# Two-layer trunk: window pooling, gated linear attention and grouped mixture-of-experts

A Trainium2 kernel in Tile, and a series of changes to it. Each change is traced through the code, then its result is given.

The kernel keeps its working data in sixteen SBUF slots of 3072 fp32 columns and reuses column ranges through `part`, so one range serves several stages in turn. Layer 0 mixes tokens over windows and layer 1 uses gated linear attention; after each, `route` picks two experts per token and `moe` walks 64 experts, gathering token rows, transposing them, multiplying by streamed weights and adding the results to DRAM. Work for the next stage is queued as `steps` and `units` and issued among the experts' instructions by `after` and `filler`. The framework records every access to a tile and inserts the semaphore waits that keep overlapping accesses in traced order, save where `declare_no_dep` drops one. `manual_schedule` fixes the order on TensorE, and `add_manual_dep` adds a few further edges.

## The inputs

The reference program's inputs, by name, type and shape:

~~~text
x: float32 [1, 1024, 1024]
c: float32 [1, 1024]
norm_gain: float32 [2, 2, 1024]
w_mod: float32 [2, 1024, 6144]
b_mod: float32 [2, 6144]
pool_w: float32 [1, 4, 256, 256]
pool_b: float32 [1, 1024]
pool_scale: float32 [1, 1024]
gla_w_in: float32 [1, 1024, 3088]
gla_w_gate: float32 [1, 16, 512]
gla_b_gate: float32 [1, 512]
gla_norm_g: float32 [1, 256]
gla_w_out: float32 [1, 1024, 1024]
moe_w_group: float32 [2, 1024, 8]
moe_b_group: float32 [2, 8]
moe_w_expert: float32 [2, 1024, 64]
moe_b_expert: float32 [2, 64]
moe_w_in: float32 [2, 64, 1024, 768]
moe_w_out: float32 [2, 64, 384, 1024]
final_norm_g: float32 [1024]
~~~

## The kernel

This version passes the check below. Parts that the changes do not touch are left out, as marked.

~~~python
from contextlib import ExitStack
import concourse.bass as bass
import concourse.tile as tile
from concourse import mybir
from concourse._compat import with_exitstack
F32 = mybir.dt.float32
I32 = mybir.dt.int32
BF16 = mybir.dt.bfloat16
F16 = mybir.dt.float16
AF = mybir.ActivationFunctionType
OP = mybir.AluOpType
AX = mybir.AxisListType
ET = mybir.EngineType
SEQ, D = 1024, 1024
NT = 8
KC = 8
NE = 64
DFF = 384
WINDOWS = (2, 4, 8, 16)
H = 4
EPS = 1e-6
BIG = 1 << 20
DEEP = 2
RING0 = (0, 1, 8, 9, 10, 11)
RING1 = (2, 3, 7, 12, 13, 9, 8, 10, 4, 11, 0, 1, 6, 5)
GW = (2, 3, 4, 5, 6, 7, 13, 14)
GS = (12, 2, 3, 4, 5, 6, 7, 13)
EXPONENT = 0x7F800000
DATA_SYNC = mybir.DependencyInfo(mybir.DependencyClass.Sync, mybir.DependencyReason.DATA)
COUNT_REASON = "the count of one expert's tokens lies between 0 and the sequence's length"
@with_exitstack
def trunk_kernel(ctx, tc, x_in, c_in, norm_gain, w_mod, b_mod, pool_w, pool_b, pool_scale,
# ... lines 33 to 36 left out
    V, S, T, G, SP = nc.vector, nc.scalar, nc.tensor, nc.gpsimd, nc.sync
    slots = ctx.enter_context(tc.tile_pool(name="slots", bufs=1))
    const = ctx.enter_context(tc.tile_pool(name="const", bufs=1))
    psum = ctx.enter_context(tc.tile_pool(name="psum", bufs=8, space=bass.MemoryType.PSUM))
    dram = ctx.enter_context(tc.tile_pool(name="dram", bufs=1, space=bass.MemoryType.DRAM))
    A = [slots.tile([128, 3072], F32, name=f"slot{i}") for i in range(16)]
    h_d = dram.tile([SEQ, D], F32, name="h_d")
    x_d = [dram.tile([SEQ, D], F32, name=f"x{i}_d") for i in range(2)]
    qk_d = dram.tile([SEQ, 1024], F32, name="qk_d")
    v_d = dram.tile([SEQ, 1024], F32, name="v_d")
    r_d = dram.tile([SEQ, 1024], F32, name="r_d")
    z_d = dram.tile([SEQ, 16], F32, name="z_d")
    def part(slot, kb, n):
        a = int(kb * 256)
        return A[slot][:, a:a + n]
    def ps():
        return psum.tile([128, 512], F32, name="ps")
    kept = const.tile([128, 4056], F32, name="kept")
    taken = [0]
    def cv(n):
        taken[0] += n
        return kept[:, taken[0] - n:taken[0]]
    X = [part(12 + t // 3, 4 * (t % 3), 1024) for t in range(NT)]
# ... lines 60 to 88 left out
    XG = [XGt[:, i, :] for i in range(4)] + [part(15, 7 + 2 * i, 512) for i in range(2)] \
        + [part(14, 2 * i, 512) for i in range(6)]
    L = XGt.rearrange("p a b -> p (a b)")[:, 0:576].rearrange("p (t f) -> p t f", t=NT)
# ... lines 92 to 124 left out
    def mod_load(l, i, slot):
        return SP.dma_start(A[slot].rearrange("p (k f) -> p k f", k=KC),
                     w_mod[l, :, i * 384:(i + 1) * 384].rearrange("(k p) f -> p k f", p=128))
    def mod_use(l, i, slot, buf, cs=cs):
        W = A[slot].rearrange("p (k f) -> p k f", k=KC)
# ... lines 130 to 142 left out
    def mod_scale(l, s):
        V.scalar_tensor_tensor(modA[:, l, s, :], mod[:, l, 24 * s + 8:24 * s + 16], 1.0,
                               C1[:, 96 + (2 * l + s) * 8:96 + (2 * l + s) * 8 + 8], op0=OP.add, op1=OP.mult)
    def sec(l, s):
        return mod[:, l, 8 * s:8 * s + 8]
    def row(col, half, diag):
        d = diag.rearrange("p (a b) -> p a b", a=4)
        V.tensor_tensor(d, ident[:, None, :].to_broadcast([128, 4, 128]),
                        col[:, 4 * half:4 * half + 4, None].to_broadcast([128, 4, 128]), op=OP.mult)
        return diag
    def row_psum(col, half, diag):
        d = row(col, half, diag)
        p = ps()
        T.matmul(p, ones, d, start=True, stop=True)
        return p
    def gate2_rows(l, dg):
        p = ps()
        for half in range(2):
            d = row(sec(l, 5), half, dg[half])
            T.matmul(p[half * 64:half * 64 + 64, :], ones[:, 0:64], d, start=True, stop=True)
        S.copy(G2, p)
    def rstd_of(ssq, dst, n):
        S.activation(dst, ssq, AF.Sqrt, bias=eps, scale=1.0 / n)
        V.reciprocal(dst, dst)
    def xn_tile(t, l, xn, scr, k):
        S.activation(scr, X[t], AF.Square, accum_out=stat[:, k, t:t + 1])
        rstd_of(stat[:, k, t:t + 1], stat[:, k, t:t + 1], D)
        V.tensor_scalar(xn, X[t], stat[:, k, t:t + 1], None, op0=OP.mult)
# ... lines 171 to 184 left out
    def route_tile(t, l, xn, scr, hT, wr, L, brow):
        xn_tile(t, l, xn, scr, 1 + 2 * l)
        route_turn(t, l, xn, hT)
        route_logits(t, hT, wr, L, brow)
    def route_turn(t, l, xn, hT):
        G.dma_start(h_d[t * 128:(t + 1) * 128, :], xn)
        hv = hT.rearrange("p (k n) -> p k n", k=KC)
        turn_tile(l, 1, xn, lambda kc: hv[:, kc, :])
    def route_logits(t, hT, wr, L, brow):
        hv = hT.rearrange("p (k n) -> p k n", k=KC)
        p = ps()
        for kc in range(KC):
            T.matmul(p[:, 0:72], hv[:, kc, :], wr[:, kc, :], start=kc == 0, stop=kc == KC - 1)
        V.tensor_tensor(L[:, t, :], p[:, 0:72], brow, op=OP.add)
    def load_router(l, wr, brow, q=G):
        q.dma_start(wr[:, :, 0:8], moe_w_group[l].rearrange("(k p) g -> p k g", p=128))
        q.dma_start(wr[:, :, 8:72], moe_w_expert[l].rearrange("(k p) g -> p k g", p=128))
        b = bass.AP
        for src, lo, n in ((moe_b_group[l], 0, 8), (moe_b_expert[l], 8, 64)):
            q.dma_start(brow[:, lo:lo + n], b(tensor=src.tensor, offset=src.offset, ap=[[0, 128], [1, n]]))
# ... lines 205 to 207 left out
    def x_away(t):
        ins = G.indirect_dma_start(out=x_d[0], out_offset=bass.IndirectOffsetOnAxis(ap=so[:, t:t + 1], axis=0),
                                   in_=X[t], in_offset=None).ins
        for m in moved:
            tc.declare_no_dep(ins, m.name, reason="each token has a row of its own")
        moved.append(ins)
    b88 = [128, 8, 8]
    def over(a, shape):
        return a[:, :, None].to_broadcast(shape)
    def as16(a):
        return a.bitcast(BF16)
    def route_consts(area):
        ones_b, trim = as16(area("ones", 64)), as16(area("trim", 64))
        V.memset(ones_b, 1.0)
        V.tensor_tensor(trim, slot_no, pno.to_broadcast([128, 128]), op=OP.is_le)
        V.tensor_scalar(trim, trim, -1.0, None, op0=OP.mult)
        return ones_b, trim
    def route(l, lo, hi, area, consts, carry=None, acc=None):
        ones_b, trim = consts
        n, c, ts = hi - lo, 3 - l, slice(lo, hi)
        b3, b4, bt = [128, n, 8], [128, n, 8, 8], [128, n, NE]
        def sm(i):
            return area(f"sm{i}", 8 * n).rearrange("p (t e) -> p t e", t=n)
        def one(i):
            return rt[:, i, ts]
        def tge(a):
            return a.rearrange("p (t g e) -> p t g e", t=n, g=8)
        def te(a):
            return a.rearrange("p (t e) -> p t e", t=n)
        def first_max(src, mx, hot, tmp, idx):
            V.tensor_reduce(mx, src, axis=AX.X, op=OP.max)
            V.tensor_tensor(tmp, src, over(mx, b3), op=OP.is_ge)
            V.tensor_tensor(tmp, tmp, rev8[:, None, :].to_broadcast(b3), op=OP.mult)
            V.tensor_reduce(idx, tmp, axis=AX.X, op=OP.max)
            V.tensor_tensor(hot, tmp, over(idx, b3), op=OP.is_equal)
# ... lines 243 to 249 left out
        def total(hot, w, sums):
            for i in range(-1 if lo else 0, n):
                T.matmul(sums, ones_b, carry if i < 0 else hot[:, i * w:(i + 1) * w],
                         start=i <= 0 and not (lo and i == 0), stop=i == n - 1)
        oh = [area(f"oh{k}", 64 * n) for k in range(2)]
        ohs = as16(area("ohs", 32 * n))
        tmp = area("tmp", 64 * n)
        R = [area(f"R{k}", 64 * c * n).rearrange("p (t c e) -> p t c e", t=n, c=c) for k in range(2)]
# ... lines 258 to 261 left out
        pk, ek, wt = ([f(k)[:, ts] for k in range(2)] for f in (pos, eid, wk))
        ohg, mt, ls, ls2, o1, o2, ex = (sm(i) for i in range(7))
        first_max(gl, mg, ohg, mt, g0)
        ohn = ohg
        if l == 0:
            hg = as16(area("hg", 32))
            big, t1, ohn = sm(8), sm(9), sm(10)
            cg, key, off, rk = (sm(11)[:, i, :] for i in range(4))
            V.tensor_copy(hg.rearrange("p (t g) -> p t g", t=NT), ohg)
            p, pc = ps(), ps()
# ... lines 272 to 281 left out
            V.tensor_reduce(off[0:1, :], pv, axis=AX.X, op=OP.add)
            V.tensor_scalar(cnt_i[:, NE + 16:NE + 24], off[0:1, :], 8.0, None, op0=OP.mult)
            V.tensor_tensor(big, big, cg[:, None, :].to_broadcast(b88), op=OP.mult)
            V.tensor_reduce(off, big, axis=AX.X, op=OP.add)
# ... lines 286 to 292 left out
            V.tensor_scalar(place, place, float(-BIG), None, op0=OP.add)
        else:
            V.tensor_scalar(g0, g0, -1.0, 8.0, op0=OP.mult, op1=OP.add)
            V.tensor_copy(place_, tok_)
# ... lines 297 to 302 left out
        for k, o in enumerate((o1, o2)):
            V.tensor_tensor(tge(oh[k]), ohn[:, :, :, None].to_broadcast(b4), o[:, :, None, :].to_broadcast(b4), op=OP.mult)
        V.tensor_tensor(ohs, oh[0], oh[1], op=OP.add)
        if hi < NT:
            with nc.allow_low_precision("a sum of at most eight ones"):
                V.tensor_reduce(carry, te(ohs).rearrange("p t e -> p e t"), axis=AX.X, op=OP.add)
        yield
        rank, pc = ps()[:, 0:64 * n], ps()
        before(ohs, 64, rank)
        if hi == NT:
            total(ohs, 64, pc[:, 0:64])
        for k in range(2):
            V.tensor_tensor(R[k][:, :, 0, :], te(oh[k]), over(tok_, bt), op=OP.mult)
# ... lines 316 to 327 left out
        def index(j, p):
            if hi < NT:
                V.tensor_scalar(acc[j][:, 0:64], p, 2.0, gcol, op0=OP.mult, op1=OP.add)
            elif acc:
                V.scalar_tensor_tensor(ig[:, j, :], p, 2.0, acc[j][:, 0:64], op0=OP.mult, op1=OP.add)
            else:
                V.tensor_scalar(ig[:, j, :], p, 2.0, gcol, op0=OP.mult, op1=OP.add)
        def rest_of(j, p):
# ... lines 336 to 340 left out
            elif acc:
                V.tensor_tensor(wsl[:, j, :], p, acc[j][:, 64:128], op=OP.add)
            else:
                V.tensor_copy(wsl[:, j, :], p)
        def weights():
# ... lines 346 to 360 left out
        def all_of(j, p):
            index(j, p[:, 0:64])
            rest_of(j, p[:, 64:64 * c])
        if hi < NT:
# ... lines 365 to 369 left out
            yield
        else:
            tables(0, 0, 1, lambda p: index(0, p[:, 0:64]))
            V.tensor_copy(cnt_i[:, 0:NE], pc[0:1, 0:NE])
            V.tensor_reduce(cnt_i[:, NE:NE + 8], pc[0:1, 0:NE].rearrange("p (g e) -> p g e", g=8), axis=AX.X, op=OP.max)
            V.tensor_reduce(cnt_i[:, NE + 8:NE + 9], pc[0:1, 0:NE], axis=AX.X, op=OP.max)
            yield
            weights()
# ... lines 378 to 382 left out
    def slots_of(dst, at, lo):
        b = [128, at.shape[1], 64]
        V.tensor_tensor(dst.rearrange("p (t s) -> p t s", s=64), over(at, b), slot_no[:, None, lo:lo + 64].to_broadcast(b),
                        op=OP.is_equal)
    hv = h_d.rearrange("t (g d) -> (t g) d", g=2)
    yv = [y.rearrange("t (g d) -> (t g) d", g=2) for y in x_d]
    def expert_load(win, wout, sl):
        behind.clear()
        for j in range(3):
            third_load(win, wout, j, sl)
    behind = []
    def queued(ins):
        if len(behind) >= DEEP:
            tc.add_manual_dep(ins.ins, behind[-DEEP].name, DATA_SYNC, reason="loads leave room for gathers")
        behind.append(ins.ins)
        return ins
    def third_load(win, wout, j, sl):
        if j < 2:
            src = win.rearrange("(k p) f -> p k f", p=128)
            return [queued(SP.dma_start(A[sl[j]].rearrange("p (k f) -> p k f", k=4), src[:, 4 * j:4 * j + 4]))]
        o = A[sl[2]].rearrange("p (k f) -> p k f", k=3)
        return [queued(SP.dma_start(o[:, 0:2, :], wout.rearrange("(g r) d -> r g d", r=192)[0:128])),
                SP.dma_start(o[0:64, 2, :], wout[128:192]),
                SP.dma_start(o[64:128, 2, :], wout[320:384])]
    def gather(idx, i):
        return G.indirect_dma_start(out=XG[i], out_offset=None, in_=hv,
                                    in_offset=bass.IndirectOffsetOnAxis(ap=idx, axis=0),
                                    bounds_check=2 * SEQ - 1, oob_is_err=False).ins
    mark = []
    def expert_in(l, i, g):
        xT = part(15, 2 * i, 512).rearrange("p (c g t) -> p c g t", c=4, g=2)
        pp = [ps(), ps()]
        for cc in range(4):
            T.transpose(pp[cc % 2][:, cc // 2 * 128:cc // 2 * 128 + 128], XG[g][:, cc * 128:(cc + 1) * 128], ident)
        for cc in range(4):
            pv = pp[cc % 2][:, cc // 2 * 128:cc // 2 * 128 + 128].rearrange("p (g t) -> p g t", g=2)
            for g in range(2):
                kc = 4 * g + cc
                sc, sh = modA[:, l, 1, kc:kc + 1], sec(l, 3)[:, kc:kc + 1]
                if cc % 2:
                    S.activation(xT[:, cc, g, :], pv[:, g, :], AF.Identity, bias=sh, scale=sc)
                else:
                    V.tensor_scalar(xT[:, cc, g, :], pv[:, g, :], sc, sh, op0=OP.mult, op1=OP.add)
    def expert_out(l, i, sl, w, sidx, y, between=None, fill=lambda n: None):
        xT = part(15, 2 * i, 512).rearrange("p (c g t) -> p c g t", c=4, g=2)
        o = A[sl[2]].rearrange("p (k f) -> p k f", k=3)
        p1 = ps()
        n = 0
        for g in range(2):
            for cc in range(4):
                W = A[sl[g]].rearrange("p (k u f) -> p k u f", k=4, u=2)[:, cc]
# ... lines 434 to 442 left out
        S.activation(hh, p1[:, 0:192], AF.Silu)
        mark[:] = [V.tensor_tensor(hh, hh, p1[:, 192:384], op=OP.mult).ins]
        p3 = ps()
        T.transpose(p3[:, 0:128], hh[:, 0:128], ident)
        for g in range(2):
            s = slice(g * 64, g * 64 + 64)
            T.matmul(p3[s, 128:192], hh[s, 128:192], ident[s, s], start=True, stop=True)
        mark.append(S.copy(hT, p3[:, 0:192]).ins)
        fill(2)
        p2 = ps()
# ... lines 453 to 460 left out
        while moved:
            tc.add_manual_dep(ins, moved.pop().name, DATA_SYNC, reason="it adds to what they wrote")
    def moe(l, ring, mb, ob, load, na, filler=None, before=None, after=None):
        nr = len(ring)
        to = ig if l else isc
        pool_only = (ET.Pool,)
        def slots_at(e):
            return [ring[(3 * e + j) % nr] for j in range(3)]
        def count(e, engines):
            return nc.values_load(cnt_i[0:1, e:e + 1], engines=engines, min_val=0, max_val=SEQ,
                                  skip_runtime_bounds_check_because=COUNT_REASON)
        def main(e):
            return mb[e % len(mb)]
        def more(e):
            return ob[e % len(ob)]
        def ahead(e):
            if e < NE:
                with tc.If(count(e, pool_only) > 64):
                    gather(ig[:, 1, e:e + 1], more(e))
        for e in range(na):
            ahead(e)
        expert_in(l, 0, main(0))
        for e in range(NE):
            i = e % 2
            sl = slots_at(e)
            def between():
                if e + 1 < NE:
                    expert_in(l, 1 - i, main(e + 1))
            if before:
                before(e)
            if e + 2 < NE:
                gather(ig[:, 0, e + 2:e + 3], main(e + 2))
            expert_out(l, i, sl, wsl[:, 0, e:e + 1], to[:, 0, e:e + 1], main(e), between,
                       (lambda n: filler(e, n)) if filler else (lambda n: None))
            if after:
                after(e)
            ahead(e + na)
            with tc.If(count(e, (ET.Pool, ET.Activation, ET.PE, ET.DVE)) > 64):
                expert_in(l, i, more(e))
                expert_out(l, i, sl, wsl[:, 1, e:e + 1], to[:, 1, e:e + 1], more(e))
            for s in range(nr + 3 * e, min(nr + 3 * e + 3, 3 * NE)):
                load(s // 3, s % 3, slots_at(s // 3))
    def rest(l, lo, hi, flag, src, sl, bufs):
        bi, bg = bufs
        base, en = ov[:, 0:1], ov[:, 1:2]
        pb, R, w = ov[:, 2:10], ov[:, 10:34], ov[:, 34:35]
        Rv = R.rearrange("p (t w) -> p t w", w=3)
        Sl = A[sl[0]][:, 0:512]
        nmax = nc.values_load(flag, min_val=0, max_val=SEQ, skip_runtime_bounds_check_because=COUNT_REASON)
        with tc.If(nmax > 128):
            V.memset(en, float(lo))
            with tc.For_i(lo, hi, 1) as e:
                n = nc.values_load(cnt_i[0:1, bass.ds(e, 1)], min_val=0, max_val=SEQ,
                                   skip_runtime_bounds_check_because=COUNT_REASON)
                with tc.If(n > 128):
                    V.memset(base, 128.0)
                    with tc.For_i(128, n, 64) as it:
                        p = ps()
                        m = 0
                        for k in range(2):
                            V.tensor_scalar(pb, pos(k), base, None, op0=OP.subtract)
                            slots_of(Sl, pb, 0)
                            V.tensor_scalar(pb, eid(k), en, None, op0=OP.is_equal)
                            for c, a in enumerate((tokno, place, wk(k))):
                                V.tensor_tensor(Rv[:, :, c], pb, a, op=OP.mult)
                            for t in range(NT):
                                for g in range(2):
                                    T.matmul(p[64 * g:64 * g + 64, 0:3], Sl[:, t * 64:(t + 1) * 64], Rv[:, t, :],
                                             start=m == 0, stop=m == 15)
                                m += 1
                        V.tensor_scalar(ovi, p[:, 0:2], 2.0, gcol, op0=OP.mult, op1=OP.add)
                        V.tensor_copy(w, p[:, 2:3])
                        gather(ovi[:, 0:1], bg)
                        expert_in(l, bi, bg)
                        expert_load(*src(e), sl)
                        expert_out(l, bi, sl, w, ovi[:, 1:2], bg)
                        V.tensor_scalar(base, base, 64.0, None, op0=OP.add)
                V.tensor_scalar(en, en, 1.0, None, op0=OP.add)
    def dump(name, at=None):
        if dbg and name in dbg:
            for t in range(NT):
                SP.dma_start(dbg[name][t * 128:(t + 1) * 128, :], X[t])
# ... lines 543 to 554 left out
    SP.dma_start(wz, gla_w_in[0][:, 3072:3088].rearrange("(k p) f -> p k f", p=128))
    V.memset(XGt, 0.0)
    V.memset(part(15, 7, 1024), 0.0)
    m01 = part(15, 6, 128)
    rw = part(15, 6.5, 128)
    band = [part(1, 8 + g, 128) for g in range(4)]
    prev = [part(1, 8.5 + g, 128) for g in range(4)]
    first = [part(15, 8 + 0.5 * g, 128) for g in range(4)]
    for g, w in enumerate(WINDOWS):
        V.tensor_scalar(m01, dm, 0.0, None, op0=OP.is_ge)
        V.scalar_tensor_tensor(m01, dm, float(w), m01, op0=OP.is_lt, op1=OP.mult)
        V.scalar_tensor_tensor(band[g], m01, 1.0 / w, ident, op0=OP.mult, op1=OP.subtract)
        V.tensor_scalar(rw, slot_no, 1.0, float(w), op0=OP.add, op1=OP.min)
        V.reciprocal(rw, rw)
        V.tensor_tensor(m01, m01, rw, op=OP.mult)
        V.tensor_tensor(first[g], m01, ident, op=OP.subtract)
        V.tensor_scalar(prev[g], dm, float(w - 128), 1.0 / w, op0=OP.is_lt, op1=OP.mult)
    todo = [(0, i) for i in range(2, 16)] + [(1, i) for i in range(8)]
    def mods(lo, hi):
        for n in range(lo, hi):
            mod_use(*todo[n], ring[n % 6], mbuf[n % 2])
            if n + 6 < len(todo):
                mod_load(*todo[n + 6], ring[n % 6])
            else:
                gw_load(GW.index(ring[n % 6]))
    def gw_load(k):
        SP.dma_start(A[GW[k]], gla_w_in[0, k * 128:(k + 1) * 128, 0:3072])
# ... lines 582 to 640 left out
    mod_scale(1, 0)
    at0 = dict(oh0=(9, 0), oh1=(9, 2), ohs=(9, 4), tmp=(9, 6), hg=(9, 8),
               ones=(9, 8.5), trim=(9, 8.75), S00=(10, 0), S01=(10, 2), S10=(10, 4), S11=(10, 6), R0=(11, 0), R1=(11, 6),
               **{f"sm{i}": (10, 8 + 0.25 * i) for i in range(12)})
    def area0(name, n):
        return part(*at0[name], n)
    def urgent(r):
        with tc.high_priority():
            next(r)
            next(r)
        next(r)
# ... lines 652 to 655 left out
    def load0(e, j, sl):
        r = e // 8
        if r not in regs:
            regs[r] = nc.values_load(cnt_i[0:1, NE + 16 + r:NE + 17 + r], engines=(ET.SP,), min_val=0, max_val=56,
                                     skip_runtime_bounds_check_because="eight times the number of a group")
        d = bass.ds(regs[r] + e % 8, 1)
        third_load(moe_w_in[0, d].rearrange("o k f -> (o k) f"), moe_w_out[0, d].rearrange("o k f -> (o k) f"), j, sl)
    for s in range(3):
        load0(0, s, RING0[0:3])
    with tc.issue_after(last):
        for s in range(3):
            load0(1, s, RING0[3:6])
# ... lines 668 to 672 left out
    stg = [part(14, 8, 512), part(14, 10, 512)]
    units, steps = [], []
    fetched, normed, turned = [], [], []
    def power(dst, src):
        V.tensor_scalar(dst, src, 1e-30, None, op0=OP.max)
        V.tensor_scalar(dst.bitcast(I32), dst.bitcast(I32), EXPONENT, None, op0=OP.bitwise_and)
    def halves(kc):
        return A[GS[kc]].bitcast(F16).rearrange("p (c b f) -> p b c f", b=2, c=6)
    def split_gw(kc):
        W, Wh, g = A[GW[kc]], halves(kc), gmax[:, kc:kc + 1]
        def top(j):
            V.tensor_reduce(gtmp[:, j:j + 1], W[:, j * 1024:(j + 1) * 1024], axis=AX.X, op=OP.max,
                            apply_absolute_value=True)
        def both():
            V.tensor_reduce(g, gtmp[:, 0:3], axis=AX.X, op=OP.max)
            power(g, g)
            V.reciprocal(ginv[:, kc:kc + 1], g)
        def parts(j):
            hi, lo = (Wh[:, b, 2 * j:2 * j + 2, :] for b in range(2))
            w = W[:, j * 1024:(j + 1) * 1024].rearrange("p (c f) -> p c f", c=2)
            S.activation(hi, w, AF.Copy, scale=ginv[:, kc:kc + 1])
            V.scalar_tensor_tensor(lo, w, ginv[:, kc:kc + 1], hi, op0=OP.mult, op1=OP.subtract)
        for j in range(3):
            steps.append(lambda j=j: top(j))
        steps.append(both)
        for j in range(3):
            steps.append(lambda j=j: parts(j))
    def scale_gw():
        V.tensor_tensor(gmul, modA[:, 1, 0, :], gmax, op=OP.mult)
        V.tensor_tensor(gadd, sec(1, 0), gmax, op=OP.mult)
        b, c8 = small8[:, 0:8], small8[:, 8:16]
        V.tensor_scalar(b, gmul, float(D) ** 0.5, None, op0=OP.mult)
        V.scalar_tensor_tensor(b, b, -1.0, b, op0=OP.mult, op1=OP.max)
        V.scalar_tensor_tensor(c8, gadd, -1.0, gadd, op0=OP.mult, op1=OP.max)
        V.tensor_tensor(b, b, c8, op=OP.add)
        V.tensor_reduce(gout, b, axis=AX.X, op=OP.max)
        p = ps()
        T.transpose(p[0:1, 0:128], gout, ident)
        V.tensor_reduce(gtmp[0:1, 0:1], p[0:1, 0:128], axis=AX.X, op=OP.max)
        p = ps()
        T.matmul(p[:, 0:1], ones[0:1, :], gtmp[0:1, 0:1], start=True, stop=True)
        V.tensor_copy(gout, p[:, 0:1])
        power(gout, gout)
        V.tensor_scalar(gout, gout, 2.0 ** -14, None, op0=OP.mult)
        V.reciprocal(gtmp[:, 0:1], gout)
        V.tensor_scalar(gmul, gmul, gtmp[:, 0:1], None, op0=OP.mult)
        V.tensor_scalar(gadd, gadd, gtmp[:, 0:1], None, op0=OP.mult)
        V.tensor_tensor(wz, wz, ginv[:, :, None].to_broadcast([128, KC, 16]), op=OP.mult)
    def prep_dma(j):
        js = slice(j * 128, j * 128 + 128)
        return G.dma_start(xs, x_d[0][js, :]).ins
# ... lines 724 to 738 left out
    def piece(j, b):
        js = slice(j * 128, j * 128 + 128)
        if b == 6:
            def small():
                p = ps()
                for kc in range(KC):
                    T.matmul(p[:, 0:16], xsv[:, kc, :], wz[:, kc, :], start=kc == 0, stop=kc == KC - 1)
                V.tensor_scalar(zst[:, j % 2, :], p[:, 0:16], gout, None, op0=OP.mult)
                G.dma_start(z_d[js, :], zst[:, j % 2, :])
            units.append(small)
            return
        bank = []
        def one(kc):
            if kc == 0:
                bank.append(ps())
            p = bank[0]
            W = halves(kc)[:, :, b, :]
            for i, (m, n) in enumerate(((0, 0), (1, 0), (0, 1))):
                T.matmul(p, hP[:, m, kc, :], W[:, n, :], start=kc + i == 0, stop=kc == KC - 1 and i == 2)
            if kc == KC - 1:
                S.activation(stg[b % 2], p, AF.Copy, scale=gout)
                G.dma_start((qk_d, v_d, r_d)[b // 2][js, b % 2 * 512:b % 2 * 512 + 512], stg[b % 2])
        for kc in range(KC):
            units.append(lambda kc=kc: one(kc))
    def run_units(n):
        while n > 0 and units:
            units.pop(0)()
            n -= 1
    def filler(e, n):
        if e < NE - 1:
            run_units(min(n, len(units) - 14) if e > NE - 6 else n)
    def after(e):
        if e < 2:
            gw_load(e + 6)
        with tc.issue_after(mark[0]), tc.issue_after(mark[1]):
            for step in steps[:4]:
                step()
        if 0 < len(steps) <= 4:
            scale_gw()
            turned.append(e)
        del steps[:4]
        if len(normed) == len(turned) > 0 and len(units) <= 6:
            run_units(len(units))
            prep_out(len(turned) - 1)
            turned.append(e)
        if len(fetched) > len(normed) and e > fetched[-1]:
            prep_norm(len(normed))
            normed.append(e)
    def before(e):
        j = len(fetched)
        if turned and e >= 8 * j + 8 and j == len(turned) - 1 and e > turned[-1] + 1:
            prep_dma(j)
            fetched.append(e)
    wo = [part((0, 1, 11)[k // 3], 4 * (k % 3), 1024) for k in range(KC)]
    def load_wo():
        for kc in range(KC):
            SP.dma_start(wo[kc], gla_w_out[0, kc * 128:(kc + 1) * 128, :])
    late = XGt[:, 2:4, :].rearrange("p a b -> p (a b)")
    wtop, top3 = late[:, 816:824], late[:, 824:827]
    wmul, wout, opow, oout = late[:, 827:828], late[:, 828:829], late[:, 829:837], late[:, 837:845]
    woh = [w.bitcast(F16).rearrange("p (b f) -> p b f", b=2) for w in [part(10, 8, 1024)] + wo[:-1]]
    def top_wo():
        for kc in range(KC):
            V.tensor_reduce(wtop[:, kc:kc + 1], wo[kc], axis=AX.X, op=OP.max, apply_absolute_value=True)
        for i, a in enumerate((wtop, C2[:, 28:30], sec(1, 2))):
            V.tensor_reduce(top3[:, i:i + 1], a, axis=AX.X, op=OP.max, apply_absolute_value=True)
    def scale_wo():
        p = ps()
        for i in range(3):
            T.transpose(p[0:1, i * 128:(i + 1) * 128], top3[:, i:i + 1], ident)
        V.tensor_reduce(top3[0:1, :], p[0:1, 0:384].rearrange("p (a b) -> p a b", a=3), axis=AX.X, op=OP.max)
        power(top3[0:1, :], top3[0:1, :])
        V.tensor_tensor(top3[0:1, 0:1], top3[0:1, 0:1], top3[0:1, 1:2], op=OP.mult)
        V.tensor_tensor(top3[0:1, 0:1], top3[0:1, 0:1], top3[0:1, 2:3], op=OP.mult)
        p = ps()
        T.matmul(p[:, 0:1], ones[0:1, :], top3[0:1, 0:1], start=True, stop=True)
        V.tensor_scalar(wout, p[:, 0:1], 2.0 ** -12, None, op0=OP.mult)
        V.reciprocal(wmul, wout)
        V.tensor_scalar(wout, wout, 2.0 ** -10, None, op0=OP.mult)
        V.tensor_scalar(wtop, sec(1, 2), wmul, None, op0=OP.mult)
        dg = [part(8, 4, 512), part(8, 6, 512)]
        for half in range(2):
            S.copy(XGt[:, half, :], row_psum(wtop, half, dg[half]))
        for kc in range(KC):
            w, g = wo[kc], C2[:, 28 + kc % 2:29 + kc % 2]
            (G if kc % 2 else V).tensor_tensor(w, w, XGt[:, 0:2, :].rearrange("p a b -> p (a b)"), op=OP.mult)
            S.activation(woh[kc][:, 0], w, AF.Copy, scale=g)
            ins = V.scalar_tensor_tensor(woh[kc][:, 1], w, g, woh[kc][:, 0], op0=OP.mult, op1=OP.subtract)
        return ins
    def mod_sum(i, slot):
        W = A[slot].rearrange("p (k f) -> p k f", k=KC)
        buf = W[:, 0, :]
        V.tensor_scalar(buf, W[:, 0, :], ccol[:, 0:1], None, op0=OP.mult)
        for k in range(1, KC):
            V.scalar_tensor_tensor(buf, W[:, k, :], ccol[:, k:k + 1], buf, op0=OP.mult, op1=OP.add)
        def columns():
            p = ps()
            for j in range(3):
                T.matmul(p[:, j:j + 1], buf[:, j * 128:(j + 1) * 128], ones[:, 0:1], start=True, stop=True)
            V.tensor_add(mod[:, 1, 3 * i:3 * i + 3], p[:, 0:3], C1[:, 48 + 3 * i:51 + 3 * i])
        return columns
    def rest0():
        for r in range(NT):
            def src(e):
                g = nc.values_load(cnt_i[0:1, NE + 16 + r:NE + 17 + r], engines=(ET.SP,), min_val=0, max_val=56,
                                   skip_runtime_bounds_check_because="eight times the number of a group")
                d = bass.ds(g + (e - 8 * r), 1)
                return moe_w_in[0, d].rearrange("o k f -> (o k) f"), moe_w_out[0, d].rearrange("o k f -> (o k) f")
            rest(0, 8 * r, 8 * r + 8, cnt_i[0:1, NE + r:NE + r + 1], src, (0, 1, 11), (0, 4))
        for j in range(NT):
            prep_dma(j)
            prep_norm(j)
            prep_out(j)
            run_units(len(units))
    for kc in range(KC):
        split_gw(kc)
    with tc.manual_schedule(engines={ET.PE}):
        moe(0, RING0, (0, 1, 2, 3), (4, 5), load0, 1, filler, before, after)
    with tc.manual_schedule(engines={ET.PE}):
        load_wo()
        top_wo()
        first = prep_dma(7)
        for i, slot in ((8, 9), (9, 10), (10, 8)):
            ins = mod_load(1, i, slot).ins
            tc.add_manual_dep(ins, first.name, DATA_SYNC, reason="what is needed sooner goes first")
            first = ins
        assert len(turned) == 8, (fetched, turned)
        prep_norm(7)
        run_units(len(units))
        with tc.high_priority():
            ins = prep_out(7)
        run_units(17)
        with tc.issue_after(ins):
            sums = [mod_sum(8, 9), mod_sum(9, 10), mod_sum(10, 8)]
        kept_units = units[:]
        units.clear()
        with tc.If(nc.values_load(cnt_i[0:1, NE + 8:NE + 9], min_val=0, max_val=SEQ,
                                  skip_runtime_bounds_check_because=COUNT_REASON) > 128):
            rest0()
            load_wo()
        units += kept_units
        for columns in sums:
            columns()
        ins = scale_wo().ins
        tc.add_manual_dep(mod_load(1, 11, 9).ins, ins.name, DATA_SYNC, reason="the branch would wait for a load before it")
    qk_t = [part(8, 0, 1024), part(8, 8, 1024)]
    v_t = [part(8, 4, 1024), part(6, 4, 1024)]
    r_t = [part(14, 4, 1024), part(14, 8, 1024)]
    X[:] = [(part(5, 8, 1024), part(6, 8, 1024), part(14, 0, 1024))[t % 3] for t in range(NT)]
    St = part(6, 0, 1024).rearrange("p (h v) -> p h v", h=H)
    T1, T2, T3, T4 = (part(10, 2 * i, 512) for i in range(4))
    AT = [part(11, 4 + 2 * i, 512).rearrange("p (h n) -> p h n", h=H) for i in range(2)]
    QK = []
    for b, s in enumerate((15, 4)):
        QK.append(dict(
            qe=part(s, 0, 512).rearrange("p (h u n) -> p h u n", u=2, n=64),
            ke=part(s, 2, 512).rearrange("p (h u n) -> p h u n", u=2, n=64),
            kd=part(s, 4, 512).rearrange("p (h u n) -> p h u n", u=2, n=64),
            q2=part(s, 6, 256).rearrange("p (h n) -> p h n", n=64),
            kA=part(s, 7, 256).rearrange("p (h n) -> p h n", n=64)))
    oT = part(15, 8, 1024).bitcast(F16).rearrange("p (b k n) -> p b k n", b=2, k=KC)
    kdT = part(4, 8, 512).rearrange("p (h n) -> p h n", h=H)
    zT = part(11, 11.5, 128)
    zall = late[:, 0:128].rearrange("p (t f) -> p t f", t=NT)
    orst = late[:, 128:160].rearrange("p (t h) -> p t h", h=H)
    dec = [late[:, 160 + 4 * b:164 + 4 * b] for b in range(2)]
    wrv = late[:, 168:744].rearrange("p (k f) -> p k f", k=KC)
    brow = late[:, 744:816]
    rmask = G2
    sq = part(11, 10.5, 256)
    xnb, hTb = part(5, 0, 1024), part(5, 4, 1024)
    V.memset(rmask, 1.0)
    V.memset(rmask.rearrange("p (c n) -> p c n", n=64)[:, :, 0:1], 0.0)
    for a in AT:
        V.memset(a, 0.0)
    causal = part(11, 10, 128).bitcast(I32)
    V.tensor_tensor(causal, slot_no, pno.to_broadcast([128, 128]), op=OP.is_ge)
    V.memset(zT[0:32, :], 1.0)
    def gl_load(t):
        o = bass.IndirectOffsetOnAxis(ap=so[:, t:t + 1], axis=0)
        G.indirect_dma_start(out=zall[:, t, :], out_offset=None, in_=z_d, in_offset=o)
        G.indirect_dma_start(out=qk_t[t % 2], out_offset=None, in_=qk_d, in_offset=o)
    def gl_load2(t):
        o = bass.IndirectOffsetOnAxis(ap=so[:, t:t + 1], axis=0)
        G.indirect_dma_start(out=v_t[t % 2], out_offset=None, in_=v_d, in_offset=o)
        ins = G.indirect_dma_start(out=r_t[t % 2], out_offset=None, in_=r_d, in_offset=o)
        G.indirect_dma_start(out=X[t], out_offset=None, in_=x_d[0], in_offset=o)
        if dbg:
            SP.dma_start(dbg["x1"][t * 128:(t + 1) * 128, :], X[t])
        return ins.ins
    flat = "p h u n -> p (h u n)"
    def gl_z(t):
        pz = ps()
        T.transpose(pz[0:16, 0:128], zall[:, t, :], ident)
        V.tensor_copy(zT[0:16, :], pz[0:16, 0:128])
    def gl_gate(t):
# ... lines 935 to 944 left out
        S.activation(T1, pu, AF.Abs)
        V.tensor_scalar(T2, pu, 0.0, None, op0=OP.min)
        S.activation(T1, T1, AF.Exp, scale=-1.0)
        S.activation(T1, T1, AF.Ln, bias=1.0)
# ... lines 949 to 967 left out
    def gl_scores(t):
        q = QK[t % 2]
        a = AT[t % 2]
        p = ps()
        pv = p.rearrange("p (h n) -> p h n", h=H)
# ... lines 973 to 986 left out
    def gl_mix(t):
        q = QK[t % 2]
        v = v_t[t % 2].rearrange("p (h f) -> p h f", h=H)
        r = r_t[t % 2].rearrange("p (h f) -> p h f", h=H)
        a = AT[t % 2]
        S.activation(r, r, AF.Silu)
        pw, po_ = opow[:, t:t + 1], oout[:, t:t + 1]
# ... lines 994 to 1005 left out
        if t < NT - 1:
            for b in range(2):
# ... lines 1008 to 1010 left out
                if t:
                    for i in range(2):
                        h = 2 * b + i
                        V.scalar_tensor_tensor(St[:, h, :], St[:, h, :], dec[t % 2][:, h:h + 1],
                                               pu[:, i * 256:(i + 1) * 256], op0=OP.mult, op1=OP.add)
                else:
                    V.tensor_copy(St[:, 2 * b:2 * b + 2, :].rearrange("p h v -> p (h v)"), pu)
        rs = orst[:, t, :]
# ... lines 1019 to 1035 left out
    def gl_out(t, half):
        p = ps()
        for kc in range(KC):
            for i, (m, n) in enumerate(((0, 0), (1, 0), (0, 1))):
                T.matmul(p, oT[:, m, kc, :], woh[kc][:, n, half * 512:(half + 1) * 512],
                         start=kc + i == 0, stop=kc == KC - 1 and i == 2)
        x = X[t][:, half * 512:(half + 1) * 512]
        V.scalar_tensor_tensor(x, p, oout[:, t:t + 1], x, op0=OP.mult, op1=OP.add)
# ... lines 1044 to 1047 left out
    gl_load(1)
    with tc.manual_schedule(engines={ET.PE}):
        gl_z(0)
        run_units(11)
        gl_gate(0)
        gl_z(1)
        run_units(10)
        gl_gate(1)
        run_units(len(units))
    pulled = [gl_load2(0), gl_load2(1)]
    def load1(e, j, sl):
        return third_load(moe_w_in[1, e], moe_w_out[1, e], j, sl)
    def fill1(lo, hi):
        for s in range(lo, hi):
            load1(s // 3, s % 3, [RING1[(s // 3 * 3 + j) % len(RING1)] for j in range(3)])
    for i in range(4):
        pulled.append(mod_load(1, 12 + i, RING1[i]).ins)
        tc.add_manual_dep(pulled[-1], pulled[-2].name, DATA_SYNC, reason="what is needed sooner goes first")
    xg_flat = XGt.rearrange("p a b -> p (a b)")
    at1 = dict(R0=(14, 0), R1=(14, 3), tmp=(14, 6), oh0=(15, 0), oh1=(15, 1.5), S00=(15, 3), S01=(15, 4.5), S10=(15, 6),
               ohs=(11, 4), **{f"sm{i}": (4, 10 + 0.1875 * i) for i in range(7)})
    at2 = dict(R0=(14, 9.5), R1=(14, 10.5), S00=(14, 7.5), S01=(14, 8), S10=(14, 8.5), S11=(14, 9),
               oh0=(15, 0), oh1=(15, 0.5), tmp=(15, 1), ohs=(15, 1.5), **{f"sm{i}": (15, 2 + 0.0625 * i) for i in range(7)})
    def area1(name, n):
        return dict(ones=C1[:, 0:64], trim=C1[:, 64:128], S11=xg_flat[:, 576:960])[name] if name not in at1 \
            else part(*at1[name], n)
    def area2(name, n):
        return part(*at2[name], n)
    held = dict(carry=as16(ov[:, 0:32]), acc=[wz_, isc_])
    with tc.manual_schedule(engines={ET.PE}):
        for t in range(NT + 2):
            for i in ((0, 1) if t == 0 else (t,) if 1 < t < NT else ()):
                gl_scores(i)
                if t == 0:
                    gl_mix(i)
            if t == 3:
                for columns in sums:
                    columns()
                fill1(0, 6)
# ... lines 1087 to 1125 left out
                next(r_a)
            if t < NT:
                gl_turn(t)
            if t + 2 < NT:
                gl_load(t + 2)
                gl_load2(t + 2)
    with tc.manual_schedule(engines={ET.PE}):
        with tc.high_priority():
            next(r_b)
        next(r_a)
        next(r_a)
        with tc.high_priority():
            next(r_b)
        next(r_b)
    fill1(6, 14)
    gather(ig[:, 0, 0:1], 0)
    gather(ig[:, 0, 1:2], 1)
    G.memset(XGt[:, 2:4, :], 0.0)
    G.memset(part(15, 7, 1024), 0.0)
    with tc.manual_schedule(engines={ET.PE}):
        moe(1, RING1, (0, 1, 2, 3), (4, 5, 6, 7, 8, 9, 10, 11), load1, 4)
    rest(1, 0, NE, cnt_i[0:1, NE + 8:NE + 9],
         lambda e: tuple(w[1, bass.ds(e, 1)].rearrange("o k f -> (o k) f") for w in (moe_w_in, moe_w_out)),
         RING1[0:3], (0, 4))
    fg = part(6, 0, 1024)
    dg = [part(6, 4, 512), part(6, 6, 512)]
    for half in range(2):
        S.copy(fg[:, half * 512:(half + 1) * 512], row_psum(C2[:, 30:38], half, dg[half]))
    xb = [part(i // 3, 4 * (i % 3), 1024) for i in range(NT)]
    scr = part(7, 0, 1024)
    for t in range(NT):
        S.dma_start(xb[t], x_d[1][t * 128:(t + 1) * 128, :])
    for t in range(NT):
        S.activation(scr, xb[t], AF.Square, accum_out=stat[:, 2, t:t + 1])
        rstd_of(stat[:, 2, t:t + 1], stat[:, 2, t:t + 1], D)
        if dbg:
            SP.dma_start(dbg["x3"][t * 128:(t + 1) * 128, :], xb[t])
        V.scalar_tensor_tensor(xb[t], xb[t], stat[:, 2, t:t + 1], fg, op0=OP.mult, op1=OP.mult)
        SP.dma_start(out[0, t * 128:(t + 1) * 128, :], xb[t])
_INS = ['x', 'c', 'norm_gain', 'w_mod', 'b_mod', 'pool_w', 'pool_b', 'pool_scale', 'gla_w_in', 'gla_w_gate',
        'gla_b_gate', 'gla_norm_g', 'gla_w_out', 'moe_w_group', 'moe_b_group', 'moe_w_expert', 'moe_b_expert',
        'moe_w_in', 'moe_w_out', 'final_norm_g']
_OUTS = [((1, 1024, 1024), 'float32')]
def kernel(**inputs):
# ... lines 1170 to 1176 left out
    for name in _INS:
        a = _np.ascontiguousarray(inputs[name])
        arrays[f"in_{name}_dram"] = a
        args.append(nc.dram_tensor(f"in_{name}_dram", a.shape, _mybir.dt.from_np(a.dtype), kind="ExternalInput").ap())
    for i, (shape, dtype) in enumerate(_OUTS):
        dt = _mybir.dt.from_np(_np.dtype(dtype))
        args.append(nc.dram_tensor(f"out_{i}_dram", shape, dt, kind="ExternalOutput").ap())
    with _tile.TileContext(nc) as tc:
        trunk_kernel(tc, *args)
    r = _run(nc, [arrays], core_ids=[0])
    return r.results[0]["out_0_dram"]
~~~

## The check

Each version is built for the chip and then run in the instruction-level simulator with its race detector on. The run must end, and the outputs must be finite and agree with the reference within bounds. A version can fail by a data race (a PSUM bank conflict among them), a semaphore race, a deadlock, NaN or inf, wrong values, a read of memory that it has not written, or a refusal by the build. The simulator fills memory that was never written with NaN and refuses most reads of bytes that still belong to an earlier tile. Tile gives a tile its slot at its first write; tiles of one tag take their slots in the order in which the code first writes them, while other ready work may be reordered; a deadlock over slots is found when the kernel is built.

## Change 1, to the kernel above

~~~diff
--- before.py
+++ after.py
@@ -887,7 +887,7 @@
     X[:] = [(part(5, 8, 1024), part(6, 8, 1024), part(14, 0, 1024))[t % 3] for t in range(NT)]
     St = part(6, 0, 1024).rearrange("p (h v) -> p h v", h=H)
     T1, T2, T3, T4 = (part(10, 2 * i, 512) for i in range(4))
-    AT = [part(11, 4 + 2 * i, 512).rearrange("p (h n) -> p h n", h=H) for i in range(2)]
+    AT = [part(10, 8 + 2 * i, 512).rearrange("p (h n) -> p h n", h=H) for i in range(2)]
     QK = []
     for b, s in enumerate((15, 4)):
         QK.append(dict(
~~~

The change moves the two AT buffers from columns of slot 11 to part(10, 8, 512) and part(10, 10, 512). Two things are to be checked: whether no value of woh[0], kept in part(10, 8, 1024), is still needed once AT is written, and whether the zeros that V.memset puts in AT survive wherever gl_mix relies on them.

`woh` starts with `part(10, 8, 1024)`, columns 2048 to 3071 of slot 10, seen as F16 with `b=2`: the high halves fill columns 2048 to 2559, the low halves 2560 to 3071. `scale_wo` writes both at kc = 0. `gl_out` reads `woh[0]` for every tile and half, three matmuls each time. The new `AT[0]` is columns 2048 to 2559 and `AT[1]` columns 2560 to 3071, the same bytes exactly.

`V.memset(a, 0.0)` is traced after `scale_wo`, so the framework puts it behind those writes and the weights are erased. `gl_scores` then works in `a = AT[t % 2]` with fp32 values. When `gl_out` reads slot 10 as F16, each word splits in two; its low mantissa half has exponent field 31 in about one pattern of 32, and that is NaN unless the fraction is zero.

`T1` to `T4` are `part(10, 2 * i, 512)` and end at column 2047, so they leave the zeros of AT alone. The first place breaks: the matmuls take NaN from slot 10.

Verdict: it produces NaN or inf.

Result: the version produced NaN or inf.

~~~text
NonfiniteError: slot10_76 has 505 nan elements, 0.77056884765625%
~~~

## Change 2, to the kernel above

This one passes the check and is taken as given; a later change starts from it.

~~~diff
--- before.py
+++ after.py
@@ -761,12 +761,12 @@
         for kc in range(KC):
             units.append(lambda kc=kc: one(kc))
     def run_units(n):
-        while n > 0 and units:
+        while n and units:
             units.pop(0)()
             n -= 1
     def filler(e, n):
         if e < NE - 1:
-            run_units(min(n, len(units) - 14) if e > NE - 6 else n)
+            run_units(n)
     def after(e):
         if e < 2:
             gw_load(e + 6)
@@ -910,7 +910,7 @@
     V.memset(rmask, 1.0)
     V.memset(rmask.rearrange("p (c n) -> p c n", n=64)[:, :, 0:1], 0.0)
     for a in AT:
-        V.memset(a, 0.0)
+        G.memset(a, 0.0)
     causal = part(11, 10, 128).bitcast(I32)
     V.tensor_tensor(causal, slot_no, pno.to_broadcast([128, 128]), op=OP.is_ge)
     V.memset(zT[0:32, :], 1.0)
@@ -1065,7 +1065,7 @@
         tc.add_manual_dep(pulled[-1], pulled[-2].name, DATA_SYNC, reason="what is needed sooner goes first")
     xg_flat = XGt.rearrange("p a b -> p (a b)")
     at1 = dict(R0=(14, 0), R1=(14, 3), tmp=(14, 6), oh0=(15, 0), oh1=(15, 1.5), S00=(15, 3), S01=(15, 4.5), S10=(15, 6),
-               ohs=(11, 4), **{f"sm{i}": (4, 10 + 0.1875 * i) for i in range(7)})
+               ohs=(10, 8), **{f"sm{i}": (4, 10 + 0.1875 * i) for i in range(7)})
     at2 = dict(R0=(14, 9.5), R1=(14, 10.5), S00=(14, 7.5), S01=(14, 8), S10=(14, 8.5), S11=(14, 9),
                oh0=(15, 0), oh1=(15, 0.5), tmp=(15, 1), ohs=(15, 1.5), **{f"sm{i}": (15, 2 + 0.0625 * i) for i in range(7)})
     def area1(name, n):
~~~

## Change 3, on top of change 2

This one passes the check and is taken as given; a later change starts from it.

~~~diff
--- before.py
+++ after.py
@@ -821,7 +821,7 @@
             S.copy(XGt[:, half, :], row_psum(wtop, half, dg[half]))
         for kc in range(KC):
             w, g = wo[kc], C2[:, 28 + kc % 2:29 + kc % 2]
-            (G if kc % 2 else V).tensor_tensor(w, w, XGt[:, 0:2, :].rearrange("p a b -> p (a b)"), op=OP.mult)
+            G.tensor_tensor(w, w, XGt[:, 0:2, :].rearrange("p a b -> p (a b)"), op=OP.mult)
             S.activation(woh[kc][:, 0], w, AF.Copy, scale=g)
             ins = V.scalar_tensor_tensor(woh[kc][:, 1], w, g, woh[kc][:, 0], op0=OP.mult, op1=OP.subtract)
         return ins
@@ -910,7 +910,7 @@
     V.memset(rmask, 1.0)
     V.memset(rmask.rearrange("p (c n) -> p c n", n=64)[:, :, 0:1], 0.0)
     for a in AT:
-        G.memset(a, 0.0)
+        V.memset(a, 0.0)
     causal = part(11, 10, 128).bitcast(I32)
     V.tensor_tensor(causal, slot_no, pno.to_broadcast([128, 128]), op=OP.is_ge)
     V.memset(zT[0:32, :], 1.0)
@@ -1065,7 +1065,7 @@
         tc.add_manual_dep(pulled[-1], pulled[-2].name, DATA_SYNC, reason="what is needed sooner goes first")
     xg_flat = XGt.rearrange("p a b -> p (a b)")
     at1 = dict(R0=(14, 0), R1=(14, 3), tmp=(14, 6), oh0=(15, 0), oh1=(15, 1.5), S00=(15, 3), S01=(15, 4.5), S10=(15, 6),
-               ohs=(10, 8), **{f"sm{i}": (4, 10 + 0.1875 * i) for i in range(7)})
+               ohs=(11, 4), **{f"sm{i}": (4, 10 + 0.1875 * i) for i in range(7)})
     at2 = dict(R0=(14, 9.5), R1=(14, 10.5), S00=(14, 7.5), S01=(14, 8), S10=(14, 8.5), S11=(14, 9),
                oh0=(15, 0), oh1=(15, 0.5), tmp=(15, 1), ohs=(15, 1.5), **{f"sm{i}": (15, 2 + 0.0625 * i) for i in range(7)})
     def area1(name, n):
~~~

## Change 4, to the kernel above

~~~diff
--- before.py
+++ after.py
@@ -1065,7 +1065,7 @@
         tc.add_manual_dep(pulled[-1], pulled[-2].name, DATA_SYNC, reason="what is needed sooner goes first")
     xg_flat = XGt.rearrange("p a b -> p (a b)")
     at1 = dict(R0=(14, 0), R1=(14, 3), tmp=(14, 6), oh0=(15, 0), oh1=(15, 1.5), S00=(15, 3), S01=(15, 4.5), S10=(15, 6),
-               ohs=(11, 4), **{f"sm{i}": (4, 10 + 0.1875 * i) for i in range(7)})
+               ohs=(10, 8), **{f"sm{i}": (4, 10 + 0.1875 * i) for i in range(7)})
     at2 = dict(R0=(14, 9.5), R1=(14, 10.5), S00=(14, 7.5), S01=(14, 8), S10=(14, 8.5), S11=(14, 9),
                oh0=(15, 0), oh1=(15, 0.5), tmp=(15, 1), ohs=(15, 1.5), **{f"sm{i}": (15, 2 + 0.0625 * i) for i in range(7)})
     def area1(name, n):
@@ -1141,7 +1141,6 @@
     gather(ig[:, 0, 0:1], 0)
     gather(ig[:, 0, 1:2], 1)
     G.memset(XGt[:, 2:4, :], 0.0)
-    G.memset(part(15, 7, 1024), 0.0)
     with tc.manual_schedule(engines={ET.PE}):
         moe(1, RING1, (0, 1, 2, 3), (4, 5, 6, 7, 8, 9, 10, 11), load1, 4)
     rest(1, 0, NE, cnt_i[0:1, NE + 8:NE + 9],
~~~

The change places at1's ohs at (10, 8) and removes the GpSimd memset of part(15, 7, 1024) before the second moe. Two things are to be checked: whether rows of XG[4] and XG[5] that a gather skips hold finite values, and whether woh[0] in part(10, 8, 1024) has had its last gl_out read when ohs is written.

`XG[4]` and `XG[5]` are `part(15, 7 + 2 * i, 512)`, columns 1792 to 2815 of slot 15. The second `moe` gathers into them when `e % 8` is 0 or 1 and the count exceeds 64, and `oob_is_err=False` leaves the rows of unused places as they were. `oT` is `part(15, 8, 1024)` in F16, so columns 2048 to 2815 of those rows keep pairs of F16 values, which `expert_in` reads as fp32.

An F16 value near 2^k in the upper half makes an fp32 word near 2^(8k-7). `scale_wo` multiplies `wout` by `2.0 ** -10` after taking `wmul`, undoing a scale of 2^10 in `oT`; such values become about 2^73. `V.tensor_tensor(hh, hh, p1[:, 192:384], op=OP.mult)` multiplies two sums of that size, near 2^146, past fp32's 2^128. The matmul of `hh[s, 128:192]` with `ident[s, s]` then multiplies infinity by zero.

`ohs` holds bf16 zeros and ones, bits 0x0000 and 0x3F80, both finite as F16, so slot 10 supplies no infinity. The stale rows of slot 15 do.

Verdict: it produces NaN or inf.

Result: the version produced NaN or inf.

~~~text
NonfiniteError: slot15_81 has 1883 nonfinite elements, 45.9716796875%
~~~

## Change 5, on top of change 3

~~~diff
--- before.py
+++ after.py
@@ -761,7 +761,7 @@
         for kc in range(KC):
             units.append(lambda kc=kc: one(kc))
     def run_units(n):
-        while n and units:
+        while n > 0 and units:
             units.pop(0)()
             n -= 1
     def filler(e, n):
@@ -910,7 +910,7 @@
     V.memset(rmask, 1.0)
     V.memset(rmask.rearrange("p (c n) -> p c n", n=64)[:, :, 0:1], 0.0)
     for a in AT:
-        V.memset(a, 0.0)
+        G.memset(a, 0.0)
     causal = part(11, 10, 128).bitcast(I32)
     V.tensor_tensor(causal, slot_no, pno.to_broadcast([128, 128]), op=OP.is_ge)
     V.memset(zT[0:32, :], 1.0)
~~~

The change restores the n > 0 test in run_units and issues the memset of both AT buffers from GpSimd. Two things are to be checked: whether G.memset on AT is ordered after the last use of wo[7] and before gl_scores and gl_mix use AT, and whether run_units still issues every unit before its stored results are read.

`wo[7]` is `part(11, 4, 1024)`, columns 1024 to 2047 of slot 11, and the two AT buffers are its halves. At kc = 7 its last readers are `S.activation(woh[kc][:, 0], w, ...)` and `V.scalar_tensor_tensor(woh[kc][:, 1], w, ...)`, both traced inside `scale_wo`. `G.memset(a, 0.0)` is traced later on the same tile, so the framework makes it wait for ScalarE and VectorE. `gl_scores` and `gl_mix` take `AT[t % 2]` later still and wait for the memset. The Trainium skill's SBUF page lets every engine except TensorE write SBUF, and zero has the same bytes from GpSimd.

The printed calls of `run_units` pass `len(units)`, 17, 11, 10, or `filler`'s `n`, as in `fill(2)`. For counts of zero or more, `n > 0` and `n` stop at the same pop. After `prep_norm(7)`, `run_units(len(units))` empties the list; `prep_out(7)` refills it, 17 units run before `gl_load(1)`, and the last `run_units(len(units))` precedes `gl_load2(0)`. Stores stay ahead of their gathers.

Verdict: it passes the check.

Result: the version passed the check.
